# A change to a kernel

A Trainium2 kernel in raw Bass. Each change is traced through the code before it is run; then its result is given, and at the end why.

## The inputs

From the reference program:

~~~python
D_MODEL = 1024
BATCH = 1
SEQ = 256
DEPTH = 2
N_A_LAYERS = DEPTH // 2
N_B_LAYERS = DEPTH - N_A_LAYERS
HG_HEADS = 8
HG_DK = D_MODEL // HG_HEADS
HG_DV = D_MODEL // HG_HEADS
HG_KEY = HG_HEADS * HG_DK
HG_VAL = HG_HEADS * HG_DV
HG_CHUNK = 64
ATT_HEADS = 8
ATT_HD = D_MODEL // ATT_HEADS
ATT_SCALE = ATT_HD ** -0.5
MOBA_BLOCK = 256
MOBA_TOPK = 3
Q_CHUNK = 16
NUM_BUCKETS = 32
MAX_DISTANCE = 1024
N_GROUPS = 4
EXPERTS_PER_GROUP = 8
N_EXPERTS = N_GROUPS * EXPERTS_PER_GROUP
EXPERT_TOPK = 2
EXPERT_FF = D_MODEL // 2
ROW_BLOCK = 128
EPS = 1e-6
kernel_name = 'hgrn2_moba_yoco_hmoe'
_drawn_inputs = setup_inputs
def setup_inputs(seed: int = 0) -> dict:
    key = jax.random.key(seed)
    ks = jax.random.split(key, 24)
    def nrm(k, shape, scale):
        return jax.random.normal(k, shape, jnp.float32) * scale
    res = (2.0 * DEPTH) ** -0.5
    return {
        'x': nrm(ks[0], (BATCH, SEQ, D_MODEL), 1.0),
        'mix_norm': 1.0 + nrm(ks[1], (DEPTH, D_MODEL), 0.05),
        'ffn_norm': 1.0 + nrm(ks[2], (DEPTH, D_MODEL), 0.05),
        'hg_w_in': nrm(ks[3], (N_A_LAYERS, D_MODEL, 2 * HG_KEY + 2 * HG_VAL), D_MODEL ** -0.5),
        'hg_lb': nrm(ks[4], (N_A_LAYERS + 1, HG_KEY), 0.5),
        'hg_o_norm': 1.0 + nrm(ks[5], (N_A_LAYERS, HG_DV), 0.05),
        'hg_w_out': nrm(ks[6], (N_A_LAYERS, HG_VAL, D_MODEL), HG_VAL ** -0.5 * res),
        'kv_norm': 1.0 + nrm(ks[7], (D_MODEL,), 0.05),
        'w_kv': nrm(ks[8], (D_MODEL, 2 * ATT_HEADS * ATT_HD), D_MODEL ** -0.5),
        'k_norm': 1.0 + nrm(ks[9], (ATT_HD,), 0.05),
        'att_w_q': nrm(ks[10], (N_B_LAYERS, D_MODEL, ATT_HEADS * ATT_HD), D_MODEL ** -0.5),
        'q_norm': 1.0 + nrm(ks[11], (N_B_LAYERS, ATT_HD), 0.05),
        'att_w_o': nrm(ks[12], (N_B_LAYERS, ATT_HEADS * ATT_HD, D_MODEL), (ATT_HEADS * ATT_HD) ** -0.5 * res),
        'rel_bias': nrm(ks[13], (NUM_BUCKETS, ATT_HEADS), 0.5),
        'moe_w_group': nrm(ks[14], (DEPTH, D_MODEL, N_GROUPS), D_MODEL ** -0.5),
        'moe_b_group': nrm(ks[15], (DEPTH, N_GROUPS), 0.01),
        'moe_w_expert': nrm(ks[16], (DEPTH, D_MODEL, N_EXPERTS), D_MODEL ** -0.5),
        'moe_b_expert': nrm(ks[17], (DEPTH, N_EXPERTS), 0.01),
        'moe_w_in': nrm(ks[18], (DEPTH, N_EXPERTS, D_MODEL, 2 * EXPERT_FF), D_MODEL ** -0.5),
        'moe_w_out': nrm(ks[19], (DEPTH, N_EXPERTS, EXPERT_FF, D_MODEL), EXPERT_FF ** -0.5 * res),
    }
def setup_inputs(seed=0):
    import zlib
    import numpy as np
    out = dict(_drawn_inputs(seed))
    spreads = {}
    factors = {'kv_norm': 4.582,
     'k_norm': 8.0,
     'q_norm': 5.829,
     'moe_b_group': 6.703,
     'moe_b_expert': 5.332}
    for name, (base, spread) in spreads.items():
        noise = np.random.default_rng([zlib.crc32(name.encode()), seed]).standard_normal(out[name].shape)
        drawn = base * np.exp(spread * noise) if base else spread * noise
        out[name] = __import__('jax').numpy.asarray(drawn.astype(out[name].dtype))
    for name, factor in factors.items():
        out[name] = (out[name] * factor).astype(out[name].dtype)
    return out
~~~

## The kernel

This version passes the check below. Parts that the changes do not touch are left out, as marked.

~~~python
import concourse.bass as bass
from concourse import mybir
from contextlib import ExitStack
FP32 = mybir.dt.float32
I32 = mybir.dt.int32
U8 = mybir.dt.uint8
ALU = mybir.AluOpType
ACT = mybir.ActivationFunctionType
AX = mybir.AxisListType
P = 128
T = 256
TT = T // P
D = 1024
KD = D // P
H = 8
LEVELS = 7
NG, EG = 4, 8
E = NG * EG
FF = 512
KF = FF // P
EPS = 1e-6
QSCALE = float(P) ** -0.5
BLK = 64
CAP = 64
PAIRS = E // 2
RING = 8
UN = 4
ITERS = PAIRS // UN
TURNS = 6 * UN // RING
MIX0, MOE0 = 0, 10
MIX1 = MOE0 + 6 * PAIRS - 1
MOE1 = MIX1 + 8
MOE = [MOE0, MOE1]
NR = 3 * P
XR = 16
FIRST = P + 7 * KD + 2 * H
LATE = 404 + 2 * KD * (NG + E)
(POW_MIX0, _, POW_O, _, _, _, POW_FFN0, _, POW_MIX1, _, POW_K, POW_Q, POW_FFN1, _) = range(1, 15)
def build(nc, x, hg_w_in, hg_w_out, w_kv, att_w_q, att_w_o, rel_bias, moe_w_in, moe_w_out, c_first, c_late, c_masks, c_bucket, c_future, out):
    with ExitStack() as ctx:
        def sb(name, shape, dt=FP32):
            return ctx.enter_context(nc.sbuf_tensor(name, shape, dt))
        def sem(name):
            return ctx.enter_context(nc.semaphore(name))
        ctx.enter_context(nc.allow_non_contiguous_dma(reason="small vectors spread over partitions"))
        ps = ctx.enter_context(nc.psum_tensor("ps", [P, 8, 512], FP32))
        bias_dram = nc.dram_tensor("bias_scratch", (H, P * (NR + 1)), FP32, kind="Internal").ap()
# ... lines 48 to 52 left out
        before = late[:, 0:P]
        ones = sb("ones", [P, P])
        masks = sb("masks", [P, LEVELS + 1, P], U8)
        slot = late[:, P:P + BLK]
        prio = late[:, P + BLK:P + BLK + EG]
# ... lines 58 to 76 left out
        def region(i, k=1):
            return work[:, i:i + k, :].rearrange("p r n -> p (r n)")
        hT = region(0).rearrange("p (k t) -> p k t", t=T)
# ... lines 80 to 82 left out
        sdiag = region(4).rearrange("p (b t) -> p b t", t=P)
        scross = region(5)[:, 0:1024].rearrange("p (h t) -> p h t", t=P)
        t_odd = region(5)[:, 1024:2048]
        v_all = region(6).rearrange("p (a n) -> p a n", n=D)
        gate = region(7).rearrange("p (a n) -> p a n", n=D)
# ... lines 88 to 144 left out
        biasload, biasout = sem("bias_in"), sem("bias_out")
        setup = sem("memsets_done")
        dv = sem("dve_step")
# ... lines 148 to 154 left out
        f_done, f_exp, k_ready, q_done, q_ready = (sem(n) for n in ("f_done", "f_exp", "k_ready", "q_done", "q_ready"))
        lev_done, upd_ready, pred_done = sem("level_done"), sem("level_operands"), sem("level_scores")
        vg_done, v_ready, g_exp, gate_ready = (sem(n) for n in ("vg_done", "v_ready", "g_exp", "gate_ready"))
        cross_ready = sem("cross_ready")
# ... lines 159 to 185 left out
        def chunk(c):
            return ring[:, c % RING, :]
        def in_extra(r, it):
            return is_int(it, 0) and r == RING
        def last_pair(it, u):
            return is_int(it, ITERS - 1) and u == UN - 1
        def ring_chunk(layer, r, it):
            return MOE[layer] + r - (0 if is_int(it, 0) and r < RING else 1)
        def gate_or_up(layer, r, it):
            c = extra if in_extra(r, it) else chunk(ring_chunk(layer, r, it))
            return rows_view(c)
        def up_view(c):
            return chunk(c).rearrange("p (k n) -> p k n", n=512)
        def down_view(c):
            return chunk(c).rearrange("p (k n) -> p k n", n=D)
        def rows_view(c):
            return c.rearrange("p (k n) -> p k n", n=2 * FF)
        def rows_of(w, half):
            return w.rearrange("(p k) n -> p k n", k=KD)[:, half * (KD // 2):(half + 1) * (KD // 2), :]
        def down_rows(w):
            return w.rearrange("(p k) n -> p k n", k=KF)
        def over_pairs(eng, body):
            body(0)
            with eng.Fori(1, ITERS - 1) as it:
                body(it)
            body(ITERS - 1)
        def is_int(v, n):
            return type(v) is int and v == n
        block = ctx.enter_context(nc.Block())
        @block.sync
        def _(sp):
            for a in range(TT):
                sp.dma_start(xs[:, a, :], x[0, a * P:(a + 1) * P, :]).then_inc(x_in[a], 16)
            sp.dma_start(first[:], c_first).then_inc(first_in, 16)
            def expert_read(layer, r, it=0):
                q = layer * PAIRS + r // 6
                if r % 6 < 2:
                    return rows_done, it * UN + (q + 1)
                if r % 6 < 4:
                    return up_done, it * (2 * UN) + (2 * q + 2)
                return down_done, it * (2 * UN) + (2 * q + 2)
            def read(c):
                if c >= MOE1:
                    return expert_read(1, c - MOE1 + 1)
                if c >= MIX1:
                    return ((kq_done, 2), (kq_done, 4), (kq_done, 6), (kq_done, 8), (av_done, 2), (av_done, 4),
                            (pr_done, 7), (pr_done, 8))[c - MIX1]
                if c >= MOE0:
                    return expert_read(0, c - MOE0 + 1)
                return ((f_done, 2), (f_done, 4), (q_done, 2), (q_done, 4), (vg_done, 2), (vg_done, 4), (vg_done, 6),
                        (vg_done, 8), (pr_done, 3), (pr_done, 4))[c]
            def load(c, dst, src):
                if c >= RING:
                    sp.wait_ge(*read(c - RING))
                sp.dma_start(dst, src).then_inc(loaded[c % RING], 16)
            def load_expert(layer, r, dst, src, it):
                c = ring_chunk(layer, r, it)
                if in_extra(r, it):
                    if layer == 0:
                        sp.wait_ge(o_done, 4)
                        sp.wait_ge(og_ready, 2 * TT)
                    else:
                        sp.wait_ge(pv_done, 4)
                        sp.wait_ge(mx_ready, H)
                    sp.dma_start(dst, src).then_inc(extra_in, 16)
                    return
                if is_int(it, 0) and r < RING:
                    sp.wait_ge(*read(c - RING))
                elif is_int(it, 0) and r < 2 * RING + 1:
                    sp.wait_ge(*expert_read(layer, r - RING - 1, it))
                else:
                    sp.wait_ge(*expert_read(layer, r - RING, it))
                sp.dma_start(dst, src).then_inc(loaded[c % RING], 16)
            def cols(w, j):
                return w[:, j * 512:(j + 1) * 512].rearrange("(k p) n -> p k n", p=P)
            f_cols = cols(hg_w_in[0], 2)
            sp.dma_start(up_view(MIX0)[:, :, 0:256], f_cols[:, :, 0:256]).then_inc(part_in, 16)
            sp.dma_start(up_view(MIX0)[:, :, 256:512], f_cols[:, :, 256:512]).then_inc(loaded[MIX0 % RING], 16)
            load(MIX0 + 1, up_view(1), cols(hg_w_in[0], 3))
            sp.dma_start(rbw, rel_bias).then_inc(rb_in, 16)
            sp.dma_start(bucket, c_bucket).then_inc(rb_in, 16)
            sp.dma_start(future, c_future).then_inc(rb_in, 16)
            sp.dma_start(masks[:], c_masks).then_inc(masks_ld, 16)
            sp.dma_start(late[:], c_late).then_inc(late_in, 16)
            for c, j in enumerate((0, 1, 6, 7, 4, 5)):
                load(MIX0 + 2 + c, up_view(MIX0 + 2 + c), cols(hg_w_in[0], j))
            for j in range(2):
                load(MIX0 + 8 + j, up_view(MIX0 + 8 + j), cols(hg_w_out[0], j))
            def expert_chunk(layer, j, e, copy, c):
                if j < 4:
                    copy(rows_view(chunk(c)), rows_of(moe_w_in[layer, e], j // 2))
                else:
                    copy(down_view(c), down_rows(moe_w_out[layer, e]))
            def experts(layer):
                def load_next(r, it):
                    if in_extra(r, it):
                        load_expert(layer, r, gate_or_up(layer, r, it), rows_of(moe_w_in[layer, 2 + r % 2], 1), it)
                    else:
                        expert_chunk(layer, r % 6, it * (2 * UN) + (2 * (r // 6) + r % 2),
                                     lambda dst, src: load_expert(layer, r, dst, src, it), ring_chunk(layer, r, it))
                def body(it):
                    order = list(range(6 * UN))
                    if is_int(it, 0):
                        order = order[0:6] + [8] + order[6:8] + order[9:]
                    if is_int(it, ITERS - 1):
                        order = order[:-4]
                    for r in order:
                        load_next(r, it)
                    if is_int(it, ITERS - 1):
                        load_last(it)
                def load_last(it):
                    for r in (6 * UN - 4, 6 * UN - 2):
# ... lines 298 to 300 left out
                        for part in range(2):
                            for x2 in range(2):
                                e = E - 2 + x2
                                if r == 6 * UN - 4:
                                    ks = slice(part * (KD // 4), (part + 1) * (KD // 4))
                                    dst = rows_view(chunk(c + x2))[:, ks, :]
                                    src = rows_of(moe_w_in[layer, e], 1)[:, ks, :]
                                    part_in = up_part_in
                                else:
# ... lines 310 to 312 left out
                                    part_in = down_part_in
                                sp.dma_start(dst, src).then_inc(loaded[(c + x2) % RING] if part else part_in, 16)
                over_pairs(sp, body)
                over(layer)
# ... lines 317 to 339 left out
            sp.wait_ge(out_done, 16 * TT)
            sp.wait_ge(biasout, 16)
        @block.gpsimd
        def _(pool):
# ... lines 344 to 346 left out
            def root(i, c0, c1):
                pool.wait_ge(ms_ready, i)
                pool.tensor_tensor(rstd[:, c0:c1], ms[:, c0:c1], mhalf[:, c0:c1], ALU.pow).then_inc(rstd_ready, 1)
            def roots(i, n):
                for a in range(TT):
                    root(i + a, a * n, (a + 1) * n)
# ... lines 353 to 355 left out
            pool.dma_start(bias_dram.rearrange("h (p n) -> h p n", p=P)[:, :, 0:NR],
                           brow.unsqueeze(1).to_broadcast([H, P, NR])).then_inc(biasout, 16)
            for g in range(4):
                root(POW_O + g, 4 * g, 4 * g + 4)
            roots(POW_FFN0, 1)
            pool.wait_ge(biasout, 16)
            pool.wait_ge(up_done, 4)
            pool.dma_start(bias, bass.AP(bias_dram.tensor, P - 1, [[NR, P], [P * (NR + 1), H], [1, T]])).then_inc(biasload, 16)
# ... lines 364 to 369 left out
        def _(act):
            def transposed(n, a, bank, dsts):
                act.wait_ge(nt_done, 2 * n + 2)
                ts = slice(a * P, (a + 1) * P)
                for dst, w in dsts:
                    src = ps[:, bank + 1, :].rearrange("p (k t) -> p k t", t=P)
                    for j in range(4):
                        i = act.activation(dst[:, 4 + j, ts], src[:, j, :], ACT.Copy, scale=wcol[:, w, 4 + j:5 + j])
                    i.then_inc(hT_act, 1)
            act.wait_ge(x_in[1], 16)
            act.activation(xn[:, 1, :], xs[:, 1, :], ACT.Square, accum_out=ms[:, 1:2]).then_inc(x_squared, 1)
            act.wait_ge(first_in, 16)
            for a in range(TT):
                transposed(a, a, 4 + 2 * a, [(hT, 0)])
            act.wait_ge(lb_in, 1)
            act.activation(lbw[:, 2:4, :], lbw[:, 0:2, :], ACT.Exp).then_inc(lb_exp, 1)
            for hp in range(4):
                act.wait_ge(f_done, hp + 1)
                act.activation(f_all[:, hp * 512:(hp + 1) * 512], ps[:, hp, :], ACT.Exp, scale=-1.0).then_inc(f_exp, 1)
            for hp in range(4):
                act.wait_ge(q_done, hp + 1)
                act.activation(qp_all[:, hp * 512:(hp + 1) * 512], ps[:, 4 + hp, :], ACT.Copy,
                               scale=QSCALE).then_inc(q_ready, 1)
            for i in range(4):
                act.wait_ge(vg_done, i + 1)
                act.activation(gate[:, i % 2, (i // 2) * 512:(i // 2 + 1) * 512], ps[:, 4 + i, :], ACT.Exp,
                               scale=-1.0).then_inc(g_exp, 1)
            act.wait_ge(biasout, 16)
            for i in range(4):
                act.wait_ge(vg_done, 5 + i)
                act.copy(v_all[:, i % 2, (i // 2) * 512:(i // 2 + 1) * 512], ps[:, 4 + i, :]).then_inc(v_ready, 1)
            for g in range(4):
                if g == 2:
                    act.wait_ge(lev_done, 9)
                    act.wait_ge(upd_ready, 8)
                    act.copy(scross, ps[:, 0:2, :].rearrange("p b (h t) -> p (b h) t", t=P)).then_inc(cross_ready, 1)
                act.wait_ge(o_done, g + 1)
                act.activation(osq[:, g // 2, (g % 2) * 512:(g % 2 + 1) * 512], ps[:, 4 + g, :],
                               ACT.Square).then_inc(osq_done, 1)
            def oT_tile(n, a, dst):
                for b in range(2):
                    act.wait_ge(ot_done, 2 * n + b + 1)
                    act.copy(dst[:, 4 * b:4 * b + 4, a * P:(a + 1) * P],
                             ps[:, 2 * a + b, :].rearrange("p (k t) -> p k t", t=P)).then_inc(oT_ready, 1)
            for a in range(TT):
                oT_tile(a, a, oT)
            def weighted_columns(layer, buf, half, bank):
                for k in range(4):
                    i = act.activation(xgT[:, buf, 4 * half + k, :], ps[:, bank, k * P:(k + 1) * P], ACT.Copy,
                                       scale=wrow[:, layer, 4 * half + k:4 * half + k + 1])
                return i
            def over(layer):
# ... lines 422 to 424 left out
                with act.If(n > 1):
                    with act.Fori(1, n) as b:
                        with act.Fori(0, PAIRS) as q:
# ... lines 428 to 430 left out
                            weighted_columns(layer, 0, 1, 5)
                            act.copy(spread, ps[:, 0, 0:T]).then_inc(s["xg"], 1)
                            act.wait_ge(s["up"], v)
                            act.activation(en, ps[:, 6, :], ACT.Exp, scale=-1.0).then_inc(s["exp"], 1)
                            act.wait_ge(s["y"], v)
                            act.copy(y, ps[:, 6:8, :].rearrange("p b n -> p (b n)")).then_inc(s["ye"], 1)
                    act.wait_ge(s["end"], 1)
            def moe(layer):
                for a in range(TT):
                    transposed((2, 6)[layer] + a, a, 2 * a, [(hrT, 3 + layer)])
                act.wait_ge(gl_ready, layer + 1)
                act.activation(gex, gpr, ACT.Exp).then_inc(gl_exp, 1)
                act.wait_ge(el_ready, layer + 1)
                act.activation(e2, dd, ACT.Exp).then_inc(el_exp, 1)
                P0 = layer * PAIRS
                def first_gathered(half):
                    act.wait_ge(gat_done, 2 * layer + half + 1)
                    if layer:
                        act.wait_ge(up_done, 2 * P0)
                    weighted_columns(layer, 0, half, 7 if half else 4).then_inc(xg_ready, 1)
                def sorted_columns(k):
                    act.wait_ge(cg_done, KD * layer + k + 1)
                    act.activation(xc[:, k, :], ps[:, k % 4, :], ACT.Copy,
                                   scale=wrow[:, layer, k:k + 1]).then_inc(cg_ready, 1)
                def windows(it, u):
                    q = P0 + u
                    if is_int(it, 0) and u == 1:
                        act.wait_ge(cg_ready, KD * (layer + 1))
                        act.wait_ge(win_ready, layer + 1)
                    if not (type(it) is int and it * UN + q < 2):
                        act.wait_ge(up_done, it * (2 * UN) + 2 * (q - 1))
                    for x2 in range(2):
                        e = it * (2 * UN) + (2 * u + x2)
                        at = act.value_load(win[0:1, layer, bass.ds(e, 1)], min_val=0, max_val=2 * T - BLK)
                        act.copy(xgT[:, u % 2, :, x2 * BLK:(x2 + 1) * BLK],
                                 xc[:, :, bass.ds(at, BLK)]).then_inc(xg_ready, 1)
                def body(it):
                    for u in range(UN):
# ... lines 469 to 472 left out
                        if not (type(it) is int and it * UN + q < 1):
                            act.wait_ge(hid_ready, it * UN + q)
                        act.activation(en, ps[:, 6, :], ACT.Exp, scale=-1.0).then_inc(exp_done, 1)
                        if first:
                            for k in range(KD // 2):
# ... lines 478 to 480 left out
                        for half in range(2):
                            act.wait_ge(down_done, it * (2 * UN) + (2 * q + 1 + half))
                            if not (type(it) is int and it * UN + q < 1):
                                act.wait_ge(c_done, it * (2 * UN) + 2 * q)
                            act.copy(y[:, half * 512:(half + 1) * 512], ps[:, 6 + half, :]).then_inc(y_ready, 1)
                        if first:
                            for k in range(KD // 2, KD):
# ... lines 488 to 496 left out
            for i in range(8):
# ... lines 498 to 502 left out
                act.activation(dst[:, a, half * 512:(half + 1) * 512], ps[:, (i // 4) * 4 + 2 * a + half, :],
                               ACT.Square, scale=rstd[:, XR + a:XR + a + 1]).then_inc(sq_done, 1)
            def heads_T(i0, dst, w):
                for b in range(4):
                    act.wait_ge(tkq_done, i0 + b + 1)
                    act.activation(dst[:, 2 * b:2 * b + 2, :], ps[:, i0 + b, :].rearrange("p (k t) -> p k t", t=T),
                                   ACT.Copy, scale=kqcol[:, w:w + 1]).then_inc(kqT_ready, 1)
            def att_v(i):
                act.wait_ge(av_done, i + 1)
                act.activation(v_all[:, i % 2, (i // 2) * 512:(i // 2 + 1) * 512], ps[:, i, :], ACT.Copy,
                               scale=rstd[:, XR + i % 2:XR + i % 2 + 1]).then_inc(av_ready, 1)
            def head_exp(h):
                act.wait_ge(mx_ready, h + 1)
                act.activation(prob[:, h, 0:P], prob[:, h, 0:P], ACT.Exp, bias=nmax[:, h, 0:1],
                               accum_out=esum[:, h, 0:1])
                act.activation(prob[:, h, P:NR], prob[:, h, P:NR], ACT.Exp, bias=nmax[:, h, 1:2],
                               accum_out=esum[:, h, 1:2]).then_inc(ex_done, 1)
            def prob_T(h):
                act.wait_ge(pt_done, h + 1)
                act.copy(probT[:, h, :], ps[:, 4 + h % 4, 0:NR]).then_inc(pT_ready, 1)
            def heads_o(b):
                act.wait_ge(pv_done, b + 1)
                act.copy(oT[:, 2 * b:2 * b + 2, :], ps[:, b, :].rearrange("p (k t) -> p k t", t=T))\
                   .then_inc(oT_ready, 1)
# ... lines 527 to 545 left out
        def _(dve):
            steps = [0]
            def link(ins):
                steps[0] += 1
                ins.then_inc(dv, 1)
                dve.wait_ge(dv, steps[0])
            def mean_ready(c0, c1, width):
                dve.tensor_scalar(ms[:, c0:c1], ms[:, c0:c1], 1.0 / width, EPS, ALU.mult, ALU.add)\
                   .then_inc(ms_ready, 1)
            def rms(i, c0, c1, width, meanwhile=lambda: None):
                mean_ready(c0, c1, width)
                meanwhile()
                dve.wait_ge(rstd_ready, i)
            def transposed(n, a, bank, dsts):
                dve.wait_ge(nt_done, 2 * n + 1)
                ts = slice(a * P, (a + 1) * P)
                for dst, w in dsts:
                    src = ps[:, bank, :].rearrange("p (k t) -> p k t", t=P)
                    dve.tensor_tensor(dst[:, 0:4, ts], src, wcol[:, w, 0:4].unsqueeze(2).to_broadcast([P, 4, P]),
                                      ALU.mult).then_inc(hT_dve, 1)
            def norm(i, junk, dst, src, a, meanwhile=lambda: None):
                link(dve.tensor_tensor_reduce(out=junk[:, a, :], in0=xs[:, a, :], in1=xs[:, a, :], scale=1.0,
                                              scalar=0.0, op0=ALU.mult, op1=ALU.add, accum_out=ms[:, a:a + 1]))
                rms(i + a, a, a + 1, D, meanwhile)
                dve.tensor_scalar(dst, src, rstd[:, a:a + 1], None, ALU.mult).then_inc(xn_ready, 1)
            def norm_rows(i, a, meanwhile=lambda: None):
                norm(i, hn, hn_rows[:, a], xs[:, a, :].rearrange("p (q k) -> p q k", k=KD), a, meanwhile)
            def add_projection(n, a, half):
                dve.wait_ge(pr_done, 4 * n + 2 * a + half + 1)
                dst = xs[:, a, half * 512:(half + 1) * 512]
                dve.tensor_tensor(dst, dst, ps[:, 4 + 2 * a + half, :], ALU.add).then_inc(x_added, 1)
                dve.wait_ge(x_added, 4 * n + 2 * a + half + 1)
            def projected_and_normed(n, i):
                add_projection(n, 0, 0)
                add_projection(n, 0, 1)
                norm_rows(i, 0)
                transposed((2, 6)[n], 0, 0, [(hrT, 3 + n)])
                add_projection(n, 1, 0)
                add_projection(n, 1, 1)
                norm_rows(i, 1, lambda: transposed((2, 6)[n] + 1, 1, 2, [(hrT, 3 + n)]))
# ... lines 586 to 605 left out
            for hp in range(4):
                sl = slice(hp * 512, (hp + 1) * 512)
                dve.wait_ge(f_exp, hp + 1)
                link(dve.tensor_scalar(f_all[:, sl], f_all[:, sl], 1.0, None, ALU.add))
                link(dve.reciprocal(f_all[:, sl], f_all[:, sl]))
                for h in (2 * hp, 2 * hp + 1):
                    hs = slice(h * T, (h + 1) * T)
                    i = dve.tensor_scalar(f_all[:, hs], f_all[:, hs], lbw[:, 1, h:h + 1], lbw[:, 0, h:h + 1],
                                          ALU.mult, ALU.add)
# ... lines 615 to 620 left out
            def level(l):
                dve.wait_ge(lev_done, l + 1)
                m = 1 << l >> 1
                if l == 0:
                    dve.tensor_tensor(qp_all, qp_all, f_all, ALU.mult).then_inc(upd_ready, 1)
                else:
                    t_now, t_next = (f_all, t_odd) if l % 2 else (t_odd, f_all)
                    tv = t_now[:, 0:2048 // m].rearrange("p (b two) -> p b two", two=2)
                    qv = qp_all.rearrange("p (b two m) -> p b two m", two=2, m=m)
                    kv = ks_all.rearrange("p (b two m) -> p b two m", two=2, m=m)
                    nb = 2048 // (2 * m)
                    dve.tensor_tensor(qv[:, :, 1, :], qv[:, :, 1, :],
                                      tv[:, :, 0].unsqueeze(2).to_broadcast([P, nb, m]), ALU.mult)
                    dve.tensor_tensor(kv[:, :, 0, :], kv[:, :, 0, :],
                                      tv[:, :, 1].unsqueeze(2).to_broadcast([P, nb, m]), ALU.mult)\
                       .then_inc(upd_ready, 1)
                    if l < LEVELS:
                        link(dve.tensor_tensor(t_next[:, 0:nb], tv[:, :, 0], tv[:, :, 1], ALU.mult))
                dve.copy_predicated(sdiag, masks[:, l:l + 1, :].to_broadcast([P, 2 * H, P]),
                                    ps[:, 0:4, :].rearrange("p b (h t) -> p (b h) t", t=P)).then_inc(pred_done, 1)
                dve.wait_ge(upd_ready, l + 1)
                dve.wait_ge(pred_done, l + 1)
            def silu_gate(i):
                gv = gate[:, i % 2, (i // 2) * 512:(i // 2 + 1) * 512]
                dve.wait_ge(g_exp, i + 1)
                link(dve.tensor_scalar(gv, gv, 1.0, None, ALU.add))
                link(dve.reciprocal(gv, gv))
                link(dve.tensor_tensor(gv, ps[:, 4 + i, :], gv, ALU.mult))
                g3 = gv.rearrange("p (h n) -> p h n", n=P)
                dve.tensor_tensor(g3, g3, onorm.unsqueeze(1).to_broadcast([P, 4, P]), ALU.mult)\
                   .then_inc(gate_ready, 1)
            dve.wait_ge(masks_ld, 16)
            dve.wait_ge(late_in, 16)
            link(dve.tensor_scalar(kqcol[:, 2:3], kqcol[:, 1:2], QSCALE, None, ALU.mult))
            dve.wait_ge(setup, 3)
            dve.wait_ge(q_ready, 4)
            dve.wait_ge(k_ready, 4)
            for l in range(LEVELS + 1):
                level(l)
                if l < 4:
                    silu_gate(l)
            dve.wait_ge(gate_ready, 4)
            def o_squares(g):
                dve.wait_ge(osq_done, g + 1)
                link(dve.tensor_reduce(ms[:, 4 * g:4 * g + 4], osq[:, g // 2, (g % 2) * 512:(g % 2 + 1) * 512]
                                       .rearrange("p (h n) -> p h n", n=P), AX.X, ALU.add))
                mean_ready(4 * g, 4 * g + 4, P)
            for a in range(TT):
                o_squares(2 * a)
                o_squares(2 * a + 1)
                for g in (2 * a, 2 * a + 1):
                    dve.wait_ge(rstd_ready, POW_O + g)
                    for j in range(4):
                        h = 4 * (g % 2) + j
                        i = dve.scalar_tensor_tensor(og[:, a, h * P:(h + 1) * P], ps[:, 4 + g, j * P:(j + 1) * P],
                                                     rstd[:, 4 * g + j:4 * g + j + 1], gate[:, a, h * P:(h + 1) * P],
                                                     ALU.mult, ALU.mult)
                    i.then_inc(og_ready, 1)
            projected_and_normed(0, POW_FFN0)
            def router(layer):
# ... lines 681 to 685 left out
                def b(v, n):
                    return v.unsqueeze(2).to_broadcast([P, TT, n])
                def one_hot(dst, tmp, v, mx, n):
                    link(dve.tensor_reduce(mx, v, AX.X, ALU.max))
                    link(dve.tensor_tensor(tmp, v, b(mx, n), ALU.is_equal))
                    link(dve.tensor_tensor(tmp, tmp, prio[:, 0:n].unsqueeze(1).to_broadcast([P, TT, n]), ALU.mult))
                    link(dve.tensor_reduce(ss, tmp, AX.X, ALU.max))
                    link(dve.tensor_tensor(dst, tmp, b(ss, n), ALU.is_equal))
                one_hot(goh, gpr, lg[:, :, 0:NG], gmx, NG)
                dve.tensor_tensor(gpr, lg[:, :, 0:NG], b(gmx, NG), ALU.subtract).then_inc(gl_ready, 1)
                link(dve.tensor_tensor(tmp32, lg[:, :, NG:].rearrange("p a (g e) -> p a g e", g=NG),
                                       goh.unsqueeze(3).to_broadcast([P, TT, NG, EG]), ALU.mult))
                link(dve.tensor_reduce(es, tmp32.rearrange("p a g e -> p a e g"), AX.X, ALU.add))
                one_hot(oh1, pr8, es, m1, EG)
# ... lines 700 to 728 left out
            def passes(layer):
                dve.wait_ge(count_done, layer + 1)
                link(dve.tensor_reduce(cmx, ps[:, 6, 0:E], AX.X, ALU.max))
                for j in range(1, 4):
                    i = dve.tensor_scalar(nblf[:, j:j + 1], cmx, float(j * CAP), None, ALU.is_gt)
                link(i)
                link(dve.tensor_reduce(nblf[:, 0:1], nblf[:, 1:4], AX.X, ALU.add))
                dve.tensor_scalar(nblk[:, layer:layer + 1], nblf[:, 0:1], 1.0, None, ALU.add).then_inc(nblk_ready, 1)
# ... lines 737 to 743 left out
                def each(v):
                    return v.unsqueeze(1).to_broadcast([P, TT, E])
# ... lines 746 to 807 left out
            def build_pick(q, signal):
                ins = dve.tensor_tensor(pick, pos[:, q].unsqueeze(3).to_broadcast([P, TT, 2, BLK]),
                                        slot.unsqueeze(1).unsqueeze(1).to_broadcast([P, TT, 2, BLK]),
                                        ALU.is_equal)
                ins.then_inc(signal, 1)
# ... lines 813 to 833 left out
                def spread_out(it, u):
                    q = P0 + u
                    dve.wait_ge(st_done, it * UN + (q + 1))
                    if not (type(it) is int and it * UN + q < 1):
                        dve.wait_ge(c_done, it * (2 * UN) + 2 * q)
                    dve.tensor_copy(spread, ps[:, 4, 0:T]).then_inc(s_ready, 1)
                def pick_for(it, u):
                    q = P0 + u
                    if is_int(it, 0) and u == 1:
                        dve.wait_ge(gat_done, 2 * (layer + 1))
                    if not (type(it) is int and it * UN + q < 1):
                        dve.wait_ge(pickw_ready, it * UN + q)
                    build_pick(it * UN + u, pick_ready)
                def weigh(it, u):
                    q = P0 + u
                    dve.wait_ge(pick_ready, it * UN + (q + 1))
                    if not (type(it) is int and it * UN + q < 1):
                        dve.wait_ge(st_done, it * UN + q)
                    dve.tensor_tensor(pickw, pick, wgt[:, it * UN + u].unsqueeze(3).to_broadcast([P, TT, 2, BLK]),
                                      ALU.mult).then_inc(pickw_ready, 1)
# ... lines 854 to 856 left out
                def body(it):
                    for u in range(UN):
                        last = last_pair(it, u)
                        weigh(it, u)
                        if not last:
                            pick_for(it, u + 1)
                        silu(it, u)
                        spread_out(it, u)
# ... lines 865 to 921 left out
        def _(pe):
            def mm(o, l, r, start=True, stop=True):
                return pe.matmul(o, l, r, start=start, stop=stop)
            def tr(o, i):
                return pe.transpose(o, i, ident)
            def arrived(c, it=0):
                pe.wait_ge(loaded[c % RING], it * (16 * TURNS) + 16 * (c // RING + 1))
            def transposes(n, a, bank, src):
                for k in range(KD):
                    i = tr(ps[:, bank + k // 4, (k % 4) * P:(k % 4 + 1) * P], src[:, a, k * P:(k + 1) * P])
                    if k % 4 == 3:
                        i.then_inc(nt_done, 1)
            def hT_ready(n):
                pe.wait_ge(hT_dve, n)
                pe.wait_ge(hT_act, n)
            def project(c, lhs, bank, a, signal):
                arrived(c)
                for k in range(KD):
                    i = mm(ps[:, bank, :], lhs[:, k, a * P:(a + 1) * P], up_view(c)[:, k, :], k == 0, k == KD - 1)
                i.then_inc(signal, 1)
            pe.wait_ge(first_in, 16)
# ... lines 943 to 945 left out
            hT_ready(2)
            for j, (signal, bank0) in enumerate(((f_done, 0), (q_done, 4))):
                for hp in range(4):
                    c = MIX0 + 2 * j + hp // 2
                    if j == 0 and hp == 0:
                        pe.wait_ge(part_in, 16)
                    else:
                        arrived(c)
                    if j == 1 and hp == 3:
                        pe.wait_ge(rb_ready, 1)
                    for h in (2 * hp, 2 * hp + 1):
                        for k in range(KD):
                            i = mm(ps[:, bank0 + hp, (h % 2) * T:(h % 2 + 1) * T],
                                   up_view(c)[:, k, (h % 4) * P:(h % 4 + 1) * P], hT[:, k, :], k == 0, k == KD - 1)
                    i.then_inc(signal, 1)
                    if j == 0 and hp == 1:
                        pe.wait_ge(rb_in, 16 * 3)
                        mm(ps[0:H, 7, 0:NR], rbw, bucket).then_inc(rb_done, 1)
            q3 = qp_all.rearrange("p (h t) -> p h t", t=T)
            k3 = ks_all.rearrange("p (h t) -> p h t", t=T)
            pe.wait_ge(k_ready, 4)
            pe.wait_ge(q_ready, 4)
            for l in range(LEVELS + 1):
                if l:
                    pe.wait_ge(upd_ready, l)
                    pe.wait_ge(pred_done, l)
                for h in range(H):
                    for a in range(TT):
                        b = 2 * h + a
                        i = mm(ps[:, b // 4, (b % 4) * P:(b % 4 + 1) * P], k3[:, h, a * P:(a + 1) * P],
                               q3[:, h, a * P:(a + 1) * P])
                i.then_inc(lev_done, 1)
                if l >= 4:
                    pe.wait_ge(gate_ready, l - 3)
                project(MIX0 + 4 + l // 2, hT, 4 + l % 4, l % 2, vg_done)
            pe.wait_ge(upd_ready, LEVELS + 1)
            pe.wait_ge(pred_done, LEVELS + 1)
            pe.wait_ge(v_ready, 4)
            for a in range(TT):
                if a:
                    for h in range(H):
                        i = mm(ps[:, h // 4, (h % 4) * P:(h % 4 + 1) * P], k3[:, h, 0:P], q3[:, h, P:T])
                    i.then_inc(lev_done, 1)
                    pe.wait_ge(cross_ready, 1)
                for h in range(H):
                    o = ps[:, 4 + 2 * a + h // 4, (h % 4) * P:(h % 4 + 1) * P]
                    if a:
                        mm(o, scross[:, h, :], v_all[:, 0, h * P:(h + 1) * P], True, False)
                    i = mm(o, sdiag[:, 2 * h + a, :], v_all[:, a, h * P:(h + 1) * P], a == 0, True)
                    if h % 4 == 3:
                        i.then_inc(o_done, 1)
            def out_and_router(layer, n, c, lhs):
                for i in range(4):
                    a, half = i // 2, i % 2
                    if layer == 0 and half == 0:
                        if a:
                            pe.wait_ge(oT_ready, 2)
# ... lines 1003 to 1008 left out
                        pe.wait_ge(oT_ready, 2 * a + 2)
                    project(c + half, lhs, 4 + i, a, pr_done)
                    if i == 2:
                        pe.wait_ge(x_added, 4 * layer + 2)
# ... lines 1013 to 1017 left out
            def router(layer, a):
                for k in range(KD):
                    if k == 0:
                        pe.wait_ge(hT_dve, (3, 9)[layer] + a)
                    if k == KD // 2:
                        pe.wait_ge(hT_act, (3, 9)[layer] + a)
                    i = mm(ps[:, 4, a * (NG + E):(a + 1) * (NG + E)], hrT[:, k, a * P:(a + 1) * P],
                           wr[:, layer, k, :], k == 0, k == KD - 1)
                if a == TT - 1:
                    i.then_inc(rt_done, 1)
            out_and_router(0, 2, MIX0 + 8, oT)
            def gather(q, bank, half, signal):
                for k in range(4):
                    for a in range(TT):
                        i = mm(ps[:, bank, k * P:(k + 1) * P], hn[:, a, (4 * half + k) * P:(4 * half + k + 1) * P],
                               pick[:, a].rearrange("p e s -> p (e s)"), a == 0, a == TT - 1)
                if signal is not None:
                    i.then_inc(signal, 1)
                return i
            def up(weights, half, buf, gate_up, ks):
                for k in ks:
                    for x2 in range(2):
                        rows = slice(x2 * BLK, (x2 + 1) * BLK)
                        i = mm(ps[rows, 6 + gate_up, :], xgT[:, buf, 4 * half + k, rows],
                               weights[x2][:, k, gate_up * 512:(gate_up + 1) * 512],
                               half == 0 and k == 0, half == 1 and k == KD // 2 - 1)
                return i
            def hidden_T(bank, signal):
                for k in range(KF):
                    i = tr(ps[:, bank, k * P:(k + 1) * P], hid[:, k * P:(k + 1) * P])
                i.then_inc(signal, 1)
            def down(c, half, signal):
                for k in range(KF):
                    for x2 in range(2):
                        rows = slice(x2 * BLK, (x2 + 1) * BLK)
                        i = mm(ps[rows, 6 + half, :], hidT[:, k, rows],
                               down_view(c + x2)[:, k, half * 512:(half + 1) * 512], k == 0, k == KF - 1)
                if signal is not None:
                    i.then_inc(signal, 1)
            def spread_T(bank, signal):
                for a in range(TT):
                    i = tr(ps[:, bank, a * P:(a + 1) * P], pickw[:, a].rearrange("p e s -> p (e s)"))
                if signal is not None:
                    i.then_inc(signal, 1)
# ... lines 1062 to 1092 left out
            def moe(layer):
                pe.wait_ge(asg_ready, layer + 1)
                mm(ps[:, 5, 0:E], before, asg[:, 0, :])
                mm(ps[:, 5, E:2 * E], ones[:], asg[:, 0, :], True, False)
                mm(ps[:, 5, E:2 * E], before, asg[:, 1, :], False, True).then_inc(pos_done, 1)
                mm(ps[:, 6, 0:E], ones[:], asg[:, 0, :], True, False)
                mm(ps[:, 6, 0:E], ones[:], asg[:, 1, :], False, True).then_inc(count_done, 1)
                mm(ps[0:E, 0, 0:P], asg[:, 0, :], ones[:], True, False)
                mm(ps[0:E, 0, 0:P], asg[:, 1, :], ones[:], False, True).then_inc(countT_done, 1)
                P0 = layer * PAIRS
                pe.wait_ge(xn_ready, (4, 8)[layer])
# ... lines 1104 to 1108 left out
                pe.wait_ge(countT_ready, layer + 1)
                mm(ps[:, 1, 0:E], countT, before[0:E, 0:E]).then_inc(first_done, 1)
                def sorted_gather(ks):
                    for k in ks:
                        if k == 0:
                            pe.wait_ge(place_ready, layer + 1)
                        if k >= 4:
                            pe.wait_ge(cg_ready, KD * layer + k - 3)
                        for a in range(TT):
                            i = mm(ps[:, k % 4, :], hn[:, a, k * P:(k + 1) * P], place[:, a, :], a == 0, a == TT - 1)
                        i.then_inc(cg_done, 1)
                def combine(it, u, start, stop):
                    q = P0 + u
                    pe.wait_ge(s_ready, it * UN + (q + 1))
                    for a in range(TT):
                        for half in range(2):
                            if a == 0:
                                pe.wait_ge(y_ready, it * (2 * UN) + (2 * q + 1 + half))
                            i = mm(ps[:, 2 * a + half, :], spread[:, a * P:(a + 1) * P],
                                   y[:, half * 512:(half + 1) * 512], start, stop)
                        i.then_inc(c_done, 1)
                def body(it):
                    for u in range(UN):
# ... lines 1132 to 1134 left out
                        first = is_int(it, 0) and u == 0
                        pe.wait_ge(xg_ready, it * (2 * UN) + (2 * q + (1 if first else 2)))
                        for half in range(2):
                            r = 6 * u + 2 * half
# ... lines 1139 to 1204 left out
            def heads_transposes(src, bank0, n0):
                for a in range(TT):
                    pe.wait_ge(kqn_ready, n0 + a + 1)
                    if a == 0:
                        pe.wait_ge(kqn_ready, n0 + 2)
                    for h in range(H):
                        i = tr(ps[:, bank0 + h // 2, (h % 2) * T + a * P:(h % 2) * T + (a + 1) * P],
                               src[:, a, h * P:(h + 1) * P])
                        if a and h % 2:
                            i.then_inc(tkq_done, 1)
            def att_v(i):
                pe.wait_ge(kqT_ready, i + 1)
                project(MIX1 + 4 + i // 2, hkvT, i, i % 2, av_done)
            def scores(h):
                if h >= 4:
                    pe.wait_ge(mx_ready, h - 3)
                bank = 4 + h % 4
                mm(ps[:, bank, 0:P], qT[:, h, 0:P], kT[:, h, 0:P])
                mm(ps[:, bank, P:NR], qT[:, h, P:T], kT[:, h, :]).then_inc(sc_done, 1)
            def probs_T(h):
                pe.wait_ge(pn_ready, h + 1)
                if h < 4:
                    pe.wait_ge(mx_ready, h + 5)
                else:
                    pe.wait_ge(pT_ready, h - 3)
                for j in range(3):
                    i = tr(ps[:, 4 + h % 4, j * P:(j + 1) * P], prob[:, h, j * P:(j + 1) * P])
                i.then_inc(pt_done, 1)
            def probs_v(b):
                pe.wait_ge(pT_ready, 2 * b + 2)
                for h in (2 * b, 2 * b + 1):
                    o = (h % 2) * T
                    mm(ps[:, b, o:o + T], v_all[:, 0, h * P:(h + 1) * P], probT[:, h, 0:T], True, False)
                    i = mm(ps[:, b, o + P:o + T], v_all[:, 1, h * P:(h + 1) * P], probT[:, h, T:NR], False, True)
                i.then_inc(pv_done, 1)
# ... lines 1240 to 1261 left out
_INS = ['x', 'hg_w_in', 'hg_w_out', 'w_kv', 'att_w_q', 'att_w_o', 'rel_bias', 'moe_w_in', 'moe_w_out']
# ... lines 1263 to 1266 left out
    masks = np.zeros((P, LEVELS + 1, P), np.uint8)
    masks[i, 0, i] = 1
# ... lines 1269 to 1278 left out
    def spread(a):
        return np.broadcast_to(a, (P, a.shape[-1]))
    def columns(a):
        return a.reshape(KD, P).T
# ... lines 1283 to 1300 left out
def kernel(**inputs):
# ... lines 1302 to 1306 left out
    def give(name, a):
        arrays[name] = a
        args.append(nc.dram_tensor(name, a.shape, mybir.dt.from_np(a.dtype), kind="ExternalInput").ap())
# ... lines 1310 to 1313 left out
    args.append(nc.dram_tensor("out_0", (1, T, D), FP32, kind="ExternalOutput").ap())
# ... lines 1315 to 1318 left out
~~~

## The check

Each version is built for the chip and then run in the instruction-level simulator with its race detector on. The run must end, and the outputs must be finite and agree with the reference within bounds. A version can fail by a data race, a semaphore race, a deadlock, NaN or inf, wrong values, a read of memory that it has not written, or a refusal by the build. The simulator fills memory that was never written with NaN and refuses most reads of bytes that still belong to an earlier tile.

## Change 1, to the kernel above

~~~diff
--- before.py
+++ after.py
@@ -232,7 +232,7 @@
                             (pr_done, 7), (pr_done, 8))[c - MIX1]
                 if c >= MOE0:
                     return expert_read(0, c - MOE0 + 1)
-                return ((f_done, 2), (f_done, 4), (q_done, 2), (q_done, 4), (vg_done, 2), (vg_done, 4), (vg_done, 6),
+                return ((f_done, 2), (f_done, 4), (q_done, 2), (q_done, 4), (vg_done, 3), (vg_done, 4), (vg_done, 7),
                         (vg_done, 8), (pr_done, 3), (pr_done, 4))[c]
             def load(c, dst, src):
                 if c >= RING:
@@ -267,7 +267,7 @@
             sp.dma_start(future, c_future).then_inc(rb_in, 16)
             sp.dma_start(masks[:], c_masks).then_inc(masks_ld, 16)
             sp.dma_start(late[:], c_late).then_inc(late_in, 16)
-            for c, j in enumerate((0, 1, 6, 7, 4, 5)):
+            for c, j in enumerate((0, 1, 6, 4, 7, 5)):
                 load(MIX0 + 2 + c, up_view(MIX0 + 2 + c), cols(hg_w_in[0], j))
             for j in range(2):
                 load(MIX0 + 8 + j, up_view(MIX0 + 8 + j), cols(hg_w_out[0], j))
@@ -391,13 +391,13 @@
                 act.activation(qp_all[:, hp * 512:(hp + 1) * 512], ps[:, 4 + hp, :], ACT.Copy,
                                scale=QSCALE).then_inc(q_ready, 1)
             for i in range(4):
-                act.wait_ge(vg_done, i + 1)
-                act.activation(gate[:, i % 2, (i // 2) * 512:(i // 2 + 1) * 512], ps[:, 4 + i, :], ACT.Exp,
-                               scale=-1.0).then_inc(g_exp, 1)
-            act.wait_ge(biasout, 16)
-            for i in range(4):
-                act.wait_ge(vg_done, 5 + i)
-                act.copy(v_all[:, i % 2, (i // 2) * 512:(i // 2 + 1) * 512], ps[:, 4 + i, :]).then_inc(v_ready, 1)
+                half = slice((i // 2) * 512, (i // 2 + 1) * 512)
+                act.wait_ge(vg_done, 2 * i + 1)
+                act.activation(gate[:, i % 2, half], ps[:, 4 + 2 * (i % 2), :], ACT.Exp, scale=-1.0).then_inc(g_exp, 1)
+                if i == 0:
+                    act.wait_ge(biasout, 16)
+                act.wait_ge(vg_done, 2 * i + 2)
+                act.copy(v_all[:, i % 2, half], ps[:, 5 + 2 * (i % 2), :]).then_inc(v_ready, 1)
             for g in range(4):
                 if g == 2:
                     act.wait_ge(lev_done, 9)
@@ -636,8 +636,14 @@
                        .then_inc(upd_ready, 1)
                     if l < LEVELS:
                         link(dve.tensor_tensor(t_next[:, 0:nb], tv[:, :, 0], tv[:, :, 1], ALU.mult))
-                dve.copy_predicated(sdiag, masks[:, l:l + 1, :].to_broadcast([P, 2 * H, P]),
-                                    ps[:, 0:4, :].rearrange("p b (h t) -> p (b h) t", t=P)).then_inc(pred_done, 1)
+                scored = ps[:, 0:4, :].rearrange("p b (h t) -> p (b h) t", t=P)
+                if l == 0:
+                    dve.copy_predicated(sdiag, masks[:, 0:1, :].to_broadcast([P, 2 * H, P]), scored).then_inc(pred_done, 1)
+                else:
+                    def odd(v):
+                        return v.rearrange("p b (n two m) -> p b n two m", two=2, m=m)[:, :, :, 1, :]
+                    dve.copy_predicated(odd(sdiag), odd(masks[:, l:l + 1, :]).to_broadcast([P, 2 * H, P // (2 * m), m]),
+                                        odd(scored)).then_inc(pred_done, 1)
                 dve.wait_ge(upd_ready, l + 1)
                 dve.wait_ge(pred_done, l + 1)
             def silu_gate(i):
@@ -645,7 +651,7 @@
                 dve.wait_ge(g_exp, i + 1)
                 link(dve.tensor_scalar(gv, gv, 1.0, None, ALU.add))
                 link(dve.reciprocal(gv, gv))
-                link(dve.tensor_tensor(gv, ps[:, 4 + i, :], gv, ALU.mult))
+                link(dve.tensor_tensor(gv, ps[:, 4 + 2 * (i % 2), :], gv, ALU.mult))
                 g3 = gv.rearrange("p (h n) -> p h n", n=P)
                 dve.tensor_tensor(g3, g3, onorm.unsqueeze(1).to_broadcast([P, 4, P]), ALU.mult)\
                    .then_inc(gate_ready, 1)
@@ -657,8 +663,8 @@
             dve.wait_ge(k_ready, 4)
             for l in range(LEVELS + 1):
                 level(l)
-                if l < 4:
-                    silu_gate(l)
+                if l % 2:
+                    silu_gate(l // 2)
             dve.wait_ge(gate_ready, 4)
             def o_squares(g):
                 dve.wait_ge(osq_done, g + 1)
@@ -969,15 +975,20 @@
                 if l:
                     pe.wait_ge(upd_ready, l)
                     pe.wait_ge(pred_done, l)
+                def asked(v):
+                    return v if l == 0 else v.rearrange("p (n two m) -> p n two m", two=2, m=1 << (l - 1))[:, :, 1, :]
                 for h in range(H):
                     for a in range(TT):
                         b = 2 * h + a
-                        i = mm(ps[:, b // 4, (b % 4) * P:(b % 4 + 1) * P], k3[:, h, a * P:(a + 1) * P],
-                               q3[:, h, a * P:(a + 1) * P])
+                        i = mm(asked(ps[:, b // 4, (b % 4) * P:(b % 4 + 1) * P]), k3[:, h, a * P:(a + 1) * P],
+                               asked(q3[:, h, a * P:(a + 1) * P]))
                 i.then_inc(lev_done, 1)
                 if l >= 4:
-                    pe.wait_ge(gate_ready, l - 3)
-                project(MIX0 + 4 + l // 2, hT, 4 + l % 4, l % 2, vg_done)
+                    if l % 2:
+                        pe.wait_ge(v_ready, l // 2 - 1)
+                    else:
+                        pe.wait_ge(gate_ready, l // 2 - 1)
+                project(MIX0 + 4 + 2 * (l // 4) + l % 2, hT, 4 + l % 4, l // 2 % 2, vg_done)
             pe.wait_ge(upd_ready, LEVELS + 1)
             pe.wait_ge(pred_done, LEVELS + 1)
             pe.wait_ge(v_ready, 4)
~~~

### Trace

1. Hunks in order.
- `read(c)` table: chunk 4's signal becomes `(vg_done, 3)` and chunk 6's becomes `(vg_done, 7)`.
- Column order becomes `(0, 1, 6, 4, 7, 5)`, so ring chunks 4..7 hold blocks 6, 4, 7, 5.
- ACT: gate exponentials and v copies interleave, `biasout` moves to trip 0, gate banks are 4 and 6, v banks are 5 and 7.
- DVE `level`: predicated copy on odd sub-blocks only for l > 0 (sdiag, masks, banks 0..3).
- DVE `silu_gate`: reads bank `4 + 2 * (i % 2)`, called at odd l as `silu_gate(l // 2)`.
- PE: score matmuls write odd sub-blocks only; the waits at l >= 4 alternate between `gate_ready` and `v_ready`; project chunk and a change.

2. Ring table. `project(MIX0 + 4 + 2 * (l // 4) + l % 2, hT, 4 + l % 4, l // 2 % 2, vg_done)` gives (chunk, bank, a): l=0 (4,4,0), l=1 (5,5,0), l=2 (4,6,1), l=3 (5,7,1), l=4 (6,4,0), l=5 (7,5,0), l=6 (6,6,1), l=7 (7,7,1). The last read of chunk 4 is the third `vg_done`, of 5 the fourth, of 6 the seventh, of 7 the eighth. The table's 3, 4, 7, 8 match exactly.

3. Column contents. Blocks 6 and 7 were gate halves 0 and 1; blocks 4 and 5 were v halves. Now chunk 4 is gate half 0, 5 is v half 0, 6 is gate half 1, 7 is v half 1. ACT trip i=2 waits for `vg_done` 5, reads bank 4 and writes `gate[:, 0, 512:1024]`; the matmul was gate half 1, a=0. Trip i=3 waits for 7, reads bank 6, a=1; its copy waits for 8 and reads bank 7. Values land where they belong.

4. Does the earlier v copy overwrite something live in region 6? Its first write is now after `vg_done` 2 instead of 5. The wait `act.wait_ge(biasout, 16)` still stands before the first copy, so the bias row's DMA read stays protected. The gate write is still after `vg_done` 1. The region's other aliases are in left-out lines; no fault is visible here.

5. Can the new waits deadlock? PE at l=4 needs `gate_ready` 1, from silu 0 after `level(1)`, which needs `lev_done` 2 and `g_exp` 1. At l=5 it needs `v_ready` 1, from ACT after `vg_done` 2 and the bias store. At l=6 it needs `gate_ready` 2, from silu 1 after `level(3)`, with `g_exp` 2 from `vg_done` 3. At l=7 it needs `v_ready` 2, from `vg_done` 4. DVE's `silu_gate(2)` after `level(5)` needs `g_exp` 3 from `vg_done` 5, issued by PE at l=4. `silu_gate(3)` needs `g_exp` 4 from `vg_done` 7, issued at l=6. Every producer precedes its consumer.

6. Bank reuse inside the level loop. Bank 4 at l=4: silu 0's PSUM read is linked before `gate_ready` 1, and the exponential precedes it through `g_exp`. Bank 5 at l=5: `v_ready` 1. Bank 6 at l=6: `gate_ready` 2. Bank 7 at l=7: `v_ready` 2. For l < 4 the banks' old q data were released by `q_ready` 4. These four reuses are covered.

7. Partial scores. For l=1, m=1: PE writes 64 odd columns of each 128-column group, and DVE reads exactly `[:, :, :, 1, :]` with m = `1 << l >> 1` = 1. For l=4, m=8 on both sides, n=8. For l=7, m=64 and n=1. Each matmul has `start=True`, so it overwrites its named columns; nothing accumulates. The even columns hold the level 0 scores and are not read. The later cross matmuls write full 128-column groups before `scross` is copied.

8. Would the omitted even sub-blocks lose mask entries? The update multiplies q in odd blocks and k in even blocks at each m, which means that level l pairs odd-block queries with even-block keys. The mask's own fill is left out, but the printed recurrence needs only odd queries. Operand shapes are [P,16,n,m] for sdiag, mask and scores; the mask has a zero step over 16 and three free dims, the same rank as `build_pick`'s operands. One PSUM source and SBUF output suit VectorE.

9. Who still reads banks 4..7 when PE starts the output matmuls? After the loop PE waits for `upd_ready` 8, `pred_done` 8 and `v_ready` 4. Banks 5 and 7 held v, released by `v_ready` 4. Bank 4 held the gate from l=4: ACT's exponential precedes `v_ready` 3, and DVE's `silu_gate(2)` ran after `level(5)`, its PSUM read completed by `link` before level 7. `pred_done` 8 therefore covers bank 4.

10. Bank 6 remains. `silu_gate(3)` is called after `level(7)` returns, hence after `pred_done` 8 has been posted and waited for. It runs the add, the reciprocal, then `link(dve.tensor_tensor(gv, ps[:, 4 + 2 * (i % 2), :], gv, ALU.mult))`, reading bank 6 for i=3. PE at a=1 writes `o = ps[:, 4 + 2 * a + h // 4, ...]`, bank 6 for h = 0..3. Is that write ordered after the read?

11. PE's path to that write: `v_ready` 4, the a=0 matmuls in banks 4 and 5, cross matmuls in banks 0 and 1, then `pe.wait_ge(cross_ready, 1)`. ACT posts `cross_ready` after `o_done` 1 and 2, its two squares, `lev_done` 9 and `upd_ready` 8. `upd_ready` 8 comes from DVE's update inside `level(7)`, before the silu. `v_ready` 4 orders only ACT's exponential of bank 6. No wait in PE's or ACT's chain names `gate_ready` 3 or 4 or any DVE step after `pred_done` 8. The only `dve.wait_ge(gate_ready, 4)` is on DVE itself and holds back nothing on PE.

12. Before the change the last silu followed `level(3)`, so later levels' `pred_done` covered its read; moving it behind the last level removed that cover. PE's write and DVE's read of bank 6 on all quadrants are now unordered. The Trainium skill's PSUM page says any two engines on the same bank and quadrant at once collide, and that semaphores must guard by bank. In time the DVE chain may well finish before ACT's three operations, but that is no ordering.

13. Wrong values would need the write to overtake the read, which typical durations make unlikely; the race detector needs only the missing edge. No deadlock, illegal operand or unwritten read was found. The forecast is a data race on PSUM bank 6 between `silu_gate(3)`'s multiply and the a=1 output matmuls.

Verdict before the run: it fails with a data race (chance of passing: 8 in 100).

### Result

The version failed with a data race.

~~~text
PsumBankConflict: PSUM bank conflict (core 0): PE WRITE(ps) and the earlier DVE READ(ps) both use PSUM bank 6, partitions 0-31, and nothing orders them: the earlier instruction is DVE instruction #80 and engine PE is only synchronized with DVE instructions through #77.
Prior Instruction I-2481 : DVE TensorTensor wait:S[dve_step]>=36 out=[dt.float32@work_set+15872:[[16384, 128], [1, 512]]] in=[dt.float32@ps_set+3072:[[4096, 128], [1, 512]], dt.float32@work_set+15872:[[16384, 128], [1, 512]]] op=AluOpType.mult  update:S[dve_step]++1
Current Instruction I-4199 :  PE Matmult wait:S[cross_ready]>=1 out=[dt.float32@ps_set+3072:[[4096, 128], [1, 128]]] in=[dt.float32@work_set+12288:[[16384, 128], [1, 128]], dt.float32@work_set+10240:[[16384, 128], [1, 128]]] start_tensor_calc=True stop_tensor_calc=False tile_size=(128, 128) tile_position=(0, 0) 
~~~

## Trying a fix

Steps 10 to 12 found this: DVE I-2481 is the multiply of `silu_gate(3)` reading PSUM bank 6, and PE I-4199, waiting only on `cross_ready`, writes it at a=1. PE knows DVE through #77, not #80. PE needs `gate_ready` 4 before that write.

~~~diff
--- before.py
+++ after.py
@@ -999,4 +999,5 @@
                     i.then_inc(lev_done, 1)
                     pe.wait_ge(cross_ready, 1)
+                    pe.wait_ge(gate_ready, 4)
                 for h in range(H):
                     o = ps[:, 4 + 2 * a + h // 4, (h % 4) * P:(h % 4 + 1) * P]
~~~

The fourth `gate_ready` increment follows the linked read of bank 6, so the wait orders every a=1 write behind it. `silu_gate(3)` needs only `g_exp` 4 from `vg_done` 7, which PE issued inside the level loop, so no cycle arises. All four increments are counted. What remains is a hidden second fault: earlier v copies may meet an alias in left-out lines, or the strided predicated copy may give wrong values. A pass is likely. Chance of passing: 87 in 100.

The patched version passed the check.

The pass confirms that the new wait orders the bank 6 write after the DVE read; the patched version was not run on a chip. It cures the fault and keeps the change. It gives up overlap between the a=1 output matmuls and the last `onorm` multiply. "Every a=1 write" is false: the `k3`/`q3` matmuls into banks 0 and 1 precede the wait. "Needs only `g_exp` 4" omits `level(7)`, hence `lev_done` 8. PE posts that before the new wait too, so there is still no cycle.

## Why change 1 failed

The rule that decides the case is that two engines may not use one PSUM bank and quadrant without an order between them; it comes from the message and the Trainium skill's PSUM page. In the original kernel the last silu followed `level(3)`, so the later `pred_done` values covered its read. PE's own wait for `gate_ready` at `l - 3`, which reached 4 at l=7, covered it too. The change moves the last silu behind `level(7)` and lets PE wait only for `gate_ready` 1 and 2, so both covers are gone. By that page a chip would be harmed if the two overlap in time: a collision error and wrong data (not run).

The trace in hindsight. The forecast of the first run was right. Step 11 decided it, by finding no wait that reaches a DVE step after `pred_done` 8; steps 10 and 12 supply the pair and the lost cover.

One side remark in step 7 is false: "The even columns hold the level 0 scores". That holds at l=1 only. At l=2 with m=2 PE writes columns 2 and 3, so column 2 holds a level 2 score, and the unread column 1 holds a level 1 score. The conclusion that unasked columns go unread stands.

Step 8 rested on the left-out mask fill and step 4 on left-out aliases of region 6. The patched version keeps the partial scores, the predicated copy on odd sub-blocks and the early v copies, and it passed. That supports both steps for the check, though the left-out lines stay unseen. The guesses about durations in steps 12 and 13 are not tested by either run. Step 13's condition for wrong values, that the write overtake the read, is too narrow for a chip: by the PSUM page, accesses that merely overlap in time in one bank and quadrant can already spoil what is read.

To carry over. When a PSUM read is moved later among the steps of one engine, recheck the semaphore values that the next writer of that bank waits for, directly or through another engine, and whether one of them is posted only once the moved read has finished.
